# A change to a kernel

A Trainium2 kernel in Tile. Each change is traced through the code before it is run; then its result is given, and at the end why.

## The inputs

From the reference program:

~~~python
D_MODEL = 1024
BATCH = 1
SEQ = 256
DEPTH = 2
N_HEADS = 8
N_KV_HEADS = 2
HEAD_DIM = 64
ATTN_WIDTH = N_HEADS * HEAD_DIM
KV_WIDTH = N_KV_HEADS * HEAD_DIM
WINDOW = 128
ROT_DIM = HEAD_DIM // 4
ROPE_THETA = 500000.0
HGRN_HEADS = 4
HGRN_HEAD_DIM = 128
HGRN_WIDTH = HGRN_HEADS * HGRN_HEAD_DIM
CHUNK = 64
NORM_EPS = 1e-6
MASK_VALUE = -1e30
SPLITS = (ATTN_WIDTH, KV_WIDTH, KV_WIDTH, ATTN_WIDTH,
          HGRN_WIDTH, HGRN_WIDTH, HGRN_WIDTH, HGRN_WIDTH,
          D_MODEL, D_MODEL)
IN_WIDTH = 2 * ATTN_WIDTH + 2 * KV_WIDTH + 4 * HGRN_WIDTH + 2 * D_MODEL
N_MIXERS = 2
N_A = (DEPTH + 1) // 2
N_B = DEPTH // 2
A_HEADS = 16
A_QK_DIM = 64
A_V_DIM = 64
A_KV_RANK = 256
IDX_HEADS = 8
IDX_DIM = 64
TOPK_MAX = 256
A_SPLITS = [A_HEADS * A_QK_DIM,
            A_HEADS * A_QK_DIM + A_KV_RANK,
            A_HEADS * A_QK_DIM + A_KV_RANK + IDX_HEADS * IDX_DIM,
            A_HEADS * A_QK_DIM + A_KV_RANK + IDX_HEADS * IDX_DIM + IDX_DIM]
B_HEADS = 8
def setup_inputs(seed=0):
    out = dict(first_inputs(seed))
    for name, value in second_inputs(seed + 1).items():
        if name != "x":
            out[name + "_2"] = value
    return out
def setup_inputs(seed=0):
    import zlib
    import numpy as np
    out = dict(_drawn_inputs(seed))
    spreads = {}
    factors = {'norm_w': 3.656,
     'attn_sinks': 8.0,
     'hgrn_norm_w': 5.477,
     'lb_logits': 8.0,
     'ada_b_2': 3.616,
     'a_kv_norm_2': 8.0,
     'b_subln_2': 8.0}
    for name, (base, spread) in spreads.items():
        noise = np.random.default_rng([zlib.crc32(name.encode()), seed]).standard_normal(out[name].shape)
        drawn = base * np.exp(spread * noise) if base else spread * noise
        out[name] = __import__('jax').numpy.asarray(drawn.astype(out[name].dtype))
    for name, factor in factors.items():
        out[name] = (out[name] * factor).astype(out[name].dtype)
    return out
~~~

## The kernel

This version passes the check below. Parts that the changes do not touch are left out, as marked.

~~~python
import bisect
import math
from contextlib import ExitStack
import numpy as np
import concourse.bass as bass
import concourse.tile as tile
from concourse import mybir
from concourse._compat import with_exitstack
F32 = mybir.dt.float32
F32R = mybir.dt.float32r
I32 = mybir.dt.int32
AF = mybir.ActivationFunctionType
ALU = mybir.AluOpType
AX = mybir.AxisListType
P = 128
T = 256
D = 1024
KD = D // P
DEPTH = 2
NEG = -1e30
HOLD = 130.0
GAP = 10000.0
HOLDERS = ("V", "S")
LEAD = 300
CYCLIC = ("raw", "hi", "lo")
SLOTS = {"raw": 3, "hi": 5, "lo": 5, "s4": 20, "tmp": 4, "s2": 9, "s1": 5, "s16": 48, "bankA": 4, "bankB": 4}
TAKEN = -3e38
DN_ALPHA = (2 * DEPTH) ** 0.25
LAM_INIT = 0.8 - 0.6 * math.exp(-0.3 * 1)
LEVELS = (1, 2, 4, 8, 16, 32, 64)
C_ID = 0
C_WIN = C_ID + P
C_TRI = C_WIN + P
C_TREE = C_TRI + P
C_RST = C_TREE + 64 * len(LEVELS)
C_FREQ = C_RST + 64
C_HOT = C_FREQ + 8
C_ONE = C_HOT + 384
C_END = C_ONE + 1
# ... lines 40 to 48 left out
        lo = 2 * m * (r // m)
# ... lines 50 to 61 left out
class XT:
    def __init__(self, hi, lo):
        self.parts = hi, lo
    def at(self, part, k, s):
        t = self.parts[part]
        per = t[0].shape[1]
        return t[k // per][:, k % per, s]
    def blk(self, part, k0, n, s):
        t = self.parts[part]
        per = t[0].shape[1]
        return t[k0 // per][:, k0 % per:k0 % per + n, s]
class Logical:
    def __init__(self, plan, cls, shape, dtype, name):
        self.plan, self.cls, self.shape, self.dtype, self.name = plan, cls, tuple(shape), dtype, name
        self.seen = []
        self.users = []
        self.slot = None
        self.real = None
        self.whole = cls.startswith("bank")
        n = 1
        for s in self.shape[1:]:
            n *= s
        idx = np.arange(n).reshape(self.shape[1:])
        self.view = View(self, (0, self.shape[0]), idx, ())
class View:
    def __init__(self, root, parts, idx, steps):
        self.root, self.parts, self.idx, self.steps = root, parts, idx, steps
    @property
    def shape(self):
        return (self.parts[1] - self.parts[0],) + self.idx.shape
    def __getitem__(self, key):
        if not isinstance(key, tuple):
            key = (key,)
        p, rest = key[0], key[1:]
        a, b, _ = p.indices(self.parts[1] - self.parts[0])
        parts = (self.parts[0] + a, self.parts[0] + b)
        return View(self.root, parts, self.idx[rest] if rest else self.idx, self.steps + (("get", key),))
    def bitcast(self, dt):
        return View(self.root, self.parts, self.idx, self.steps + (("bitcast", dt),))
    def to_broadcast(self, shape):
        return View(self.root, self.parts, np.broadcast_to(self.idx, tuple(shape[1:])),
                    self.steps + (("to_broadcast", shape),))
    def rearrange(self, pattern, **sizes):
        left, right = (side.replace("(", " ( ").replace(")", " ) ").split()[1:] for side in pattern.split("->"))
        groups, cur, names = [], None, []
        for tok in left:
            if tok == "(":
                cur = []
            elif tok == ")":
                groups.append(cur)
                cur = None
            elif cur is not None:
                cur.append(tok)
            else:
                groups.append([tok])
        dims = []
        for g, size in zip(groups, self.idx.shape, strict=True):
            known = 1
            for n in g:
                known *= sizes.get(n, 1)
            for n in g:
                dims.append(sizes.get(n, size // known))
                names.append(n)
        out = self.idx.reshape(dims)
        order, merged, cur = [], [], None
        for tok in right:
            if tok == "(":
                cur = []
            elif tok == ")":
                merged.append(cur)
                cur = None
            else:
                order.append(names.index(tok))
                if cur is not None:
                    cur.append(tok)
                else:
                    merged.append([tok])
        out = out.transpose(order)
        size = dict(zip(names, dims))
        shape = []
        for g in merged:
            n = 1
            for t in g:
                n *= size[t]
            shape.append(n)
        return View(self.root, self.parts, out.reshape(shape), self.steps + (("rearrange", (pattern, sizes)),))
    def resolve(self):
        ap = self.root.real
        for kind, arg in self.steps:
            if kind == "get":
                ap = ap[arg]
            elif kind == "rearrange":
                ap = ap.rearrange(arg[0], **arg[1])
            elif kind == "raw":
                ap = arg(ap)
            else:
                ap = getattr(ap, kind)(arg)
        return ap
    def mask(self):
        flat = np.unique(self.idx)
        a, b = int(flat[0]), int(flat[-1]) + 1
        return (a, b, None if b - a == flat.size else flat)
def overlap(x, y):
    (p, m), (q, n) = x, y
    if p[0] >= q[1] or q[0] >= p[1] or m[0] >= n[1] or n[0] >= m[1]:
        return False
    if m[2] is None and n[2] is None:
        return True
    if m[2] is None:
        return bool(((n[2] >= m[0]) & (n[2] < m[1])).any())
    if n[2] is None:
        return bool(((m[2] >= n[0]) & (m[2] < n[1])).any())
    return bool(np.intersect1d(m[2], n[2], assume_unique=True).size)
def covers(x, y):
    (p, m), (q, n) = x, y
    if p[0] > q[0] or p[1] < q[1] or m[0] > n[0] or m[1] < n[1]:
        return False
    if m[2] is None:
        return True
    if n[2] is None:
        return False
    return m[2].size >= n[2].size and bool(np.isin(n[2], m[2], assume_unique=True).all())
# ... lines 184 to 186 left out
WAIT = {("S", "S"): 153.0, ("S", "V"): 142.0, ("S", "PE"): 271.0, ("S", "SP"): 80.0,
# ... lines 188 to 190 left out
class Plan:
    WINDOW, COLUMNS = 3413.333, 3060.0
    def __init__(self, slots):
        self.ops = []
        self.tiles = []
        self.slots = slots
        self.anchor = True
        self.names = {}
    def tile(self, cls, shape, dtype, name):
        n = self.names[name] = self.names.get(name, -1) + 1
        t = Logical(self, cls, shape, dtype, f"{name}_{n}")
        self.tiles.append(t)
        return t.view
# ... lines 204 to 233 left out
    def after(self, o, q):
        if q is not None and q is not o and q not in o.preds:
            o.preds.add(q)
            q.succs.append(o)
# ... lines 238 to 244 left out
        after = {}
# ... lines 246 to 259 left out
    def schedule(self, engines, table_cost=1283.0, hwdge=450.0, dma_first=1150.0):
        WINDOW, COLUMNS = self.WINDOW, self.COLUMNS
# ... lines 262 to 393 left out
    def emit(self, make):
        for o in self.order:
            for t in o.tiles:
                if t.real is None:
                    t.real = make(t)
            res = lambda v: v.resolve() if isinstance(v, View) else v
            o.call(*[res(v) for v in o.args], **{k: res(v) for k, v in o.kw.items()})
class Recorder:
    def __init__(self, plan, eng, real, cost):
        self._p, self._e, self._r, self._c = plan, eng, real, cost
# ... lines 404 to 418 left out
TABLES = {AF.Exp: "exp", AF.Sigmoid: "sigmoid", AF.Ln: "ln", AF.Sin: "sin"}
def free_size(v):
    n = 1
    for s in v.shape[1:]:
        n *= s
    return n
# ... lines 425 to 444 left out
def cost_scalar(name, args, kw):
    n = free_size(args[0])
    c = (51 if args[1].root.whole else 94) + n / 1.2
    c += 93 * ("accum_out" in kw) + 93 * sum(isinstance(kw.get(k), View) for k in ("scale", "bias"))
    return c, TABLES.get(args[2]), ""
def cost_tensor(name, args, kw):
    if name == "transpose":
        return 107.0, 256.0, "pe"
    n = free_size(args[2])
    share = args[1].shape[0] / 128.0
    if args[1].root.dtype == F32R:
        return 2 + max(n, 256) / 2.4, n * share, "pe"
    return 4 + max(4 * n, 512) / 2.4, 4 * n * share, "pe"
def cost_dma(name, args, kw):
    v = args[0] if isinstance(args[0], View) else args[1]
    run = min(x.shape[-1] for x in args if hasattr(x, "shape"))
    return free_size(v) * 4 * v.shape[0] / 360.0 * (2 if run < 128 else 1), None, "dma"
def raw_view(v, fn):
    return View(v.root, v.parts, v.idx, v.steps + (("raw", fn),))
def rows(ap, off, n, parts=P):
    return bass.AP(tensor=ap.tensor, offset=ap.offset + off, ap=[[0, parts], [1, n]])
def record(nc, plan, a, out, dbg):
    slots = plan.slots
    V = Recorder(plan, "V", nc.vector, cost_vector)
    S = Recorder(plan, "S", nc.scalar, cost_scalar)
    PE = Recorder(plan, "PE", nc.tensor, cost_tensor)
    SP = Recorder(plan, "SP", nc.sync, cost_dma)
    def fixed(shape, dt, name):
        cls = "fixed_" + name
        slots[cls] = 1
        return plan.tile(cls, shape, dt, name)
    def dram(shape, name):
        cls = "dram"
        slots[cls] = slots.get(cls, 0) + 1
        return plan.tile(cls, shape, F32, name)
    def big(name, dt=F32):
        return plan.tile("s4", [P, 1024], dt, name)
    def tmpE(name):
        return plan.tile("tmp", [P, 1024], F32, name)
    tmpW = tmpE
    def half(name, dt=F32):
        return plan.tile("s2", [P, 512], dt, name)
    def small(name, n=16, dt=F32):
        return plan.tile("s16" if n <= 16 else "s1", [P, n], dt, name)
    def bankA(name):
        return plan.tile("bankA", [P, 512], F32, name)
    def bankB(name):
        return plan.tile("bankB", [P, 512], F32, name)
    def tt(o, x, y, op):
        return V.tensor_tensor(o, x, y, op=op)
    def stt(o, x, s, y, op0, op1, **kw):
        return V.scalar_tensor_tensor(o, x, s, y, op0=op0, op1=op1, **kw)
    def ts(o, x, s1, s2_, op0, op1=None):
        if op1 is None:
            return V.tensor_scalar(o, x, s1, None, op0=op0)
        return V.tensor_scalar(o, x, s1, s2_, op0=op0, op1=op1)
    def act(o, x, f, **kw):
        return S.activation(o, x, f, **kw)
    def later_load(dst, src):
        q = plan.ops[max(0, len(plan.ops) - 1 - LEAD)]
        plan.after(SP.dma_start(dst, src), q)
    def mm(o, l, r, first, last=False):
        return PE.matmul(o, l, r, start=first, stop=last, skip_group_check=True)
    def dump(name, ap):
        if name in dbg:
            SP.dma_start(dbg[name], ap)
    MUL, ADD, SUB, MAX, MIN = ALU.mult, ALU.add, ALU.subtract, ALU.max, ALU.min
# ... lines 512 to 517 left out
    def wunit(src, k, n, name):
        raw = plan.tile("raw", [P, 2048], F32, "raw")
        rv = raw[:, :k * n].rearrange("p (k n) -> p k n", k=k)
        SP.dma_start(rv, src)
        return split(rv, k, n, name)
    def split(rv, k, n, name):
        per = 1024 // n
        outs = []
        for k0 in range(0, k, per):
            kk = min(per, k - k0)
            hi = plan.tile("hi", [P, 1024], F32R, "whi")
            lo = plan.tile("lo", [P, 1024], F32R, "wlo")
# ... lines 530 to 535 left out
    def wcols(w, nk, c0, n, name):
        wv = w.rearrange("(k p) n -> p k n", p=P)
        per = max(1, 2048 // n)
        res = []
        for k0 in range(0, nk, per):
            kk = min(per, nk - k0)
            res += wunit(wv[:, k0:k0 + kk, c0:c0 + n], kk, n, name)
            background(1)
        return res
    def mm3_tok(o, xT, k, tb, w, first, last):
        s = slice(tb * P, tb * P + P)
        mm(o, xT.at(0, k, s), w[0], first)
        mm(o, xT.at(0, k, s), w[1], False)
        mm(o, xT.at(1, k, s), w[0], False, last)
    def mm3_feat(o, wh, wl, xT, k, s, first, last):
        mm(o, wh, xT.at(0, k, s), first)
        mm(o, wh, xT.at(1, k, s), False)
        mm(o, wl, xT.at(0, k, s), False, last)
    def gemm_tok(xT, ws, n, evac):
        nk = len(ws)
        for tb in range(2):
            o = bankA("gt")
            for k in range(nk):
                mm3_tok(o[:, :n], xT, k, tb, ws[k], k == 0, k == nk - 1)
            evac(tb, o[:, :n])
    def gemm_feat(xT, ws, n, evac):
        nk = len(ws)
        for c in range(0, n // P, 2):
            o = bankA("gf").rearrange("p (c t) -> p c t", c=2)
            for cc in range(2):
                cs = slice((c + cc) * P, (c + cc + 1) * P)
                for k in range(nk):
                    mm3_feat(o[:, cc], ws[k][0][:, cs], ws[k][1][:, cs], xT, k, slice(0, T),
                             cc == 0 and k == 0, False)
            evac(c // 2, o)
    def gemm_out(w, xT, evac):
        acc = [[bankA("go") for _ in range(2)] for _ in range(2)]
        for kh in range(2):
            ws = [wunit(w.rearrange("(k p) n -> p k n", p=P)[:, 4 * kh:4 * kh + 4, 512 * ch:512 * ch + 512], 4, 512,
                        "wo") for ch in range(2)]
            background(2)
            for i in range(4):
                tb, ch = (i % 2, i // 2) if kh == 0 else (i // 2, i % 2)
                for k in range(4):
                    mm3_tok(acc[tb][ch], xT, 4 * kh + k, tb, ws[ch][k], kh == 0 and k == 0, kh == 1 and k == 3)
        for tb in range(2):
            evac(tb, acc[tb])
    def new_xT(name, nk=8):
        return XT(*([big(f"{name}{w}{i}", F32R).rearrange("p (k t) -> p k t", k=4) for i in range(nk // 4)]
                    for w in "hl"))
    def new_xT4(name):
        return new_xT(name, 4)
    def to_xT(src, xT, k0, tb, n=4, dst=None):
        o = bankB("tr").rearrange("p (k t) -> p k t", k=4)
        for j in range(n):
            PE.transpose(o[:, j], src[:, j * P:(j + 1) * P], ident)
        s = slice(tb * P, tb * P + P)
        put_xT(o[:, :n], xT, k0, n, s)
    def to_xT_affine(src, xT, k0, tb, A, B=None):
        o = bankB("tr").rearrange("p (k t) -> p k t", k=4)
        for j in range(4):
            PE.transpose(o[:, j], src[:, j * P:(j + 1) * P], ident)
        s = slice(tb * P, tb * P + P)
        hi, lo = (xT.blk(w, k0, 4, s) for w in (0, 1))
        if B is None:
            for j in range(4):
                act(hi[:, j], o[:, j], AF.Copy, scale=A[:, k0 + j:k0 + j + 1])
                stt(lo[:, j], o[:, j], A[:, k0 + j:k0 + j + 1], hi[:, j].bitcast(F32), MUL, SUB)
            return
        f = half("aff").rearrange("p (k t) -> p k t", k=4)
        for j in range(4):
            ts(f[:, j], o[:, j], A[:, k0 + j:k0 + j + 1], B[:, k0 + j:k0 + j + 1], MUL, ADD)
        act(hi, f, AF.Copy)
        tt(lo, f, hi.bitcast(F32), SUB)
    def put_xT(src, xT, k0, n, s):
        hi = xT.blk(0, k0, n, s)
        act(hi, src, AF.Copy)
        tt(xT.blk(1, k0, n, s), src, hi.bitcast(F32), SUB)
    def rsqrt(dst, ssq, n, scale, eps):
        v = small("rv", 8)[:, :n]
        y = small("ry", 8)[:, :n]
        t = small("rt", 8)[:, :n]
        b = small("rb", 8, I32)[:, :n]
        s26 = 2.0 ** 26
        ts(v, ssq, scale * s26, eps * s26, MUL, ADD)
        ts(b, v.bitcast(I32), 1, None, ALU.logical_shift_right)
        ts(y.bitcast(I32), b, -1.0, float(0xDF3759DF - 2 ** 32), MUL, ADD)
        for i, c in enumerate((3.0, 12.0, 768.0)):
            if n == 1:
                stt(t, y, v, y, MUL, MUL)
            else:
                tt(t, y, y, MUL)
                tt(t, t, v, MUL)
            stt(dst if i == 2 else y, t, c, y, SUB, MUL)
    pending = []
    def background(n):
        for _ in range(n):
            if pending:
                go = pending.pop(0)
                if go is not None:
                    go()
    def flush():
        while pending:
            background(1)
    xsrc = a["x"].rearrange("o (b p) d -> p (o b) d", p=P)
    SP.dma_start(x[:, 0], xsrc[:, 0])
    SP.dma_start(cst, a["consts"])
    SP.dma_start(x[:, 1], xsrc[:, 1])
    vec1, vec2 = half("vec1")[:, :P], half("vec2")[:, :P]
    VG, VB, VF, VC, VL, VN = 0, 32, 64, 72, 80, 88
    V.memset(vec1, 0.0)
    V.memset(vec2, 0.0)
    for r0, name, n in ((VG, "ln_g_2", 32), (VB, "ln_b_2", 32), (VF, "final_norm_w", 8), (VC, "c_2", 8),
                        (VL, "lb_logits", 8), (VN, "norm_w", 16)):
        s = a[name]
        SP.dma_start(vec1[r0:r0 + n], bass.AP(tensor=s.tensor, offset=s.offset, ap=[[P, n], [1, P]]))
    s = a["ada_b_2"]
    SP.dma_start(vec2[:96], bass.AP(tensor=s.tensor, offset=s.offset, ap=[[P, 96], [1, P]]))
    pos_i = fixed([P, 2], I32, "pos_i")
    SP.dma_start(pos_i, a["positions"].rearrange("o (b p) -> p (o b)", p=P))
    sinkr = fixed([P, 2, 8], F32, "sinkr")
    SP.dma_start(sinkr, rows(a["attn_sinks"], 0, 16).rearrange("p (l h) -> p l h", l=2))
# ... lines 658 to 682 left out
    CC = fixed([P, 2, 16], F32, "CC")
    SS = fixed([P, 2, 16], F32, "SS")
# ... lines 685 to 690 left out
    MAGIC = 1.5 * 2.0 ** 23
    for sh in (17, 6, 0):
# ... lines 693 to 703 left out
    act(hs, ang, AF.Sin, scale=0.5)
# ... lines 705 to 713 left out
    SH_T, SC_T, G_T, SH_C, SC_C, G_C = range(6)
    def ada_split(l, sp):
        accs = {}
        def unit(u):
            def go():
                raw = plan.tile("raw", [P, 2048], F32, "raw")
                rv = raw.rearrange("p (k n) -> p k n", k=2)
                wv = a["ada_w_2"][l].rearrange("(k p) n -> p k n", p=P)
                SP.dma_start(rv, wv[:, 2 * u:2 * u + 2, sp * D:(sp + 1) * D])
                if u == 0:
                    accs["a"] = big("acc")
                acc = accs["a"]
                for k in range(2):
                    kk = 2 * u + k
                    if kk == 0:
                        ts(acc, rv[:, k], sc_col[:, 0:1], None, MUL)
                    else:
                        stt(acc, rv[:, k], sc_col[:, kk:kk + 1], acc, MUL, ADD)
                if u == 3:
                    o = bankB("ad")
                    plan.anchor = False
                    for j in range(8):
                        PE.matmul(o[:, j:j + 1], acc[:, j * P:(j + 1) * P], one, start=j == 0, stop=True,
                                  skip_group_check=True)
                    plan.anchor = True
                    tt(modc[l][:, sp], o[:, :8], col2[:, l * 48 + sp * 8:l * 48 + sp * 8 + 8], ADD)
            return go
        return [unit(u) for u in range(4)]
    grow_d = [[dram([8, P], f"grow{l}{i}") for i in range(2)] for l in range(DEPTH)]
    affA = [fixed([P, 2, 8], F32, f"affA{l}") for l in range(DEPTH)]
    affB = [fixed([P, 2, 8], F32, f"affB{l}") for l in range(DEPTH)]
    def derive_aff(l, i):
        c = modc[l]
        sc, sh = (SC_T, SH_T) if i == 0 else (SC_C, SH_C)
        def go():
            if i == 0 and l == 0:
                stt(affA[l][:, i], c[:, sc], 1.0, col1[:, VF:VF + 8], ADD, MUL)
                V.tensor_copy(affB[l][:, i], c[:, sh])
                return
            n = 16 * l + 8 * i - 8 if i == 0 else 16 * l
            stt(affA[l][:, i], c[:, sc], 1.0, col1[:, VG + n:VG + n + 8], ADD, MUL)
            stt(affB[l][:, i], c[:, sc], 1.0, col1[:, VB + n:VB + n + 8], ADD, MUL)
            tt(affB[l][:, i], affB[l][:, i], c[:, sh], ADD)
        return go
    def derive_g(l, i):
        def go():
            d = small("gp1", 8)
            ts(d, modc[l][:, G_T if i == 0 else G_C], 1.0, None, ADD)
            o = bankB("dr")
            plan.anchor = False
            PE.transpose(o[:8, :P], d, ident)
            plan.anchor = True
            r = small("drow", P)
            V.tensor_copy(r[:8], o[:8, :P])
            SP.dma_start(grow_d[l][i], r[:8])
        return go
    def g_row(l, i):
        t = big("grow")
        later_load(t, raw_view(grow_d[l][i], lambda ap: bass.AP(tensor=ap.tensor, offset=ap.offset, ap=[[0, P], [1, D]])))
        return t
    def in_row(ap, off, name, n=D):
        t = big(name)
        later_load(t[:, :n], rows(ap, off, n))
        return t
    def ada(l, sps, then, spacing):
        us = [u for sp in sps for u in ada_split(l, sp)]
        for u in us:
            pending.extend([None] * spacing + [u])
        pending.extend(then)
    pending.extend([None] * 8)
    ada(0, (SC_T, SH_T), [derive_aff(0, 0)], 2)
    ada(0, (G_T,), [derive_g(0, 0)], 2)
    ada(0, (SC_C, SH_C), [derive_aff(0, 1)], 2)
    def softmax_group(banks, biases, nh, nk, den, nm, name, sink=None, pre=None):
        mx = small("mx")
        ps = []
        for j in range(2):
            s = half("sc" + name)
            sv = s[:, :nh * nk].rearrange("p (h k) -> p h k", h=nh)
            bv = banks[j][:, :nh * nk].rearrange("p (h k) -> p h k", h=nh)
            for i in range(nh):
                c = 2 * i + j
                V.tensor_tensor_reduce(sv[:, i], bv[:, i], biases(j, i), 1.0, -3.0e38, ADD, MAX, mx[:, c:c + 1])
            ps.append(sv)
        n = 2 * nh
        if sink is None:
            ts(nm[:, :n], mx[:, :n], -1.0, None, MUL)
        else:
            stt(nm[:, :n], mx[:, :n], -1.0, sink, MUL, MIN)
        for j in range(2):
            for i in range(nh):
                c = 2 * i + j
                act(ps[j][:, i], ps[j][:, i], AF.Exp, bias=nm[:, c:c + 1], accum_out=den[:, c:c + 1])
        return ps
# ... lines 808 to 823 left out
    def normed(tb):
        ssq = small("ssq", 8)
        h = tmpE("h")
        act(h, x[:, tb], AF.Square, accum_out=ssq[:, :1])
        rs = small("rs", 8)
        rsqrt(rs[:, :1], ssq[:, :1], 1, 1.0 / D, 1e-6)
        ts(h, x[:, tb], rs[:, :1], None, MUL)
        return h, rs
    def silu_tok(ws, xT, name):
        t = big(name)
        def evac(tb, o):
            d = t[:, tb * 512:(tb + 1) * 512]
            act(d, o, AF.Sigmoid)
            tt(d, d, o, MUL)
        gemm_tok(xT, ws, 512, evac)
        return t
    def first_layer(l):
# ... lines 841 to 843 left out
        xT = new_xT("hT")
        for tb in range(2):
            h, _ = normed(tb)
            for q in range(2):
                to_xT_affine(h[:, q * 512:(q + 1) * 512], xT, 4 * q, tb, col1[:, VN + 8 * l:VN + 8 * l + 8])
        vh = big("vh")
        def evac_v(tb, o):
            act(vh[:, tb * 512:(tb + 1) * 512], o, AF.Copy)
        gemm_tok(xT, wcols(w, KD, 2304, 512, "i"), 512, evac_v)
        kin, lf, qin = big("kin"), tmpW("lf"), big("qin")
        v4 = lambda t: t.rearrange("p (h t) -> p h t", h=4)
        def evac_f(c, o):
            d = slice(2 * c, 2 * c + 2)
            act(v4(lf)[:, d], o, AF.Sigmoid)
            act(v4(kin)[:, d], o, AF.Sigmoid, scale=-1.0)
            for h in range(2 * c, 2 * c + 2):
                ts(v4(lf)[:, h], v4(lf)[:, h], oml[:, l, h:h + 1], lb[:, l, h:h + 1], MUL, ADD)
                ts(v4(kin)[:, h], v4(kin)[:, h], oml[:, l, h:h + 1], None, MUL)
        gemm_feat(xT, wcols(w, KD, 1792, 512, "f"), 512, evac_f)
        def evac_q(c, o):
            d = slice(2 * c, 2 * c + 2)
            act(v4(qin)[:, d], o, AF.Sigmoid)
            tt(v4(qin)[:, d], v4(qin)[:, d], o, MUL)
        gemm_feat(xT, wcols(w, KD, 1280, 512, "q"), 512, evac_q)
        tiny = tmpE("tiny")
        BIG = 2.0 ** 80
# ... lines 870 to 881 left out
        AT = big("AT")
# ... lines 883 to 890 left out
        def pairs(t, m_):
            return t.rearrange("p (n two m) -> p n two m", two=2, m=m_)
        for li, m_ in enumerate(LEVELS):
            E = tmpE("E")
            W = tmpW("W")
# ... lines 896 to 917 left out
        E = tmpE("E")
        W = tmpW("W")
# ... lines 920 to 934 left out
        AX_ = half("AX")
# ... lines 936 to 941 left out
        for tb in range(2):
# ... lines 943 to 963 left out
        for tb in range(2):
            qkv.append(big("qkv"))
        wq = wcols(w, KD, 0, 512, "aq")
        def evac_aq(tb, o):
            act(qkv[tb][:, :512], o, AF.Copy, scale=0.125)
        gemm_tok(xT, wq, 512, evac_aq)
        def evac_kv(tb, o):
            act(qkv[tb][:, 512:768], o, AF.Copy)
# ... lines 972 to 975 left out
        for tb in range(2):
# ... lines 977 to 997 left out
        for tb in range(2):
# ... lines 999 to 1003 left out
            for p0, p1 in groups:
# ... lines 1005 to 1014 left out
                es = small("es", 8)
                tt(es[:, :2 * nh], nm[:, :2 * nh], nsink[:, hs_], SUB)
                act(es[:, :2 * nh], es[:, :2 * nh], AF.Exp)
                tt(es[:, :2 * nh], es[:, :2 * nh], den[:, :2 * nh], ADD)
                V.reciprocal(rden[:, hs_], es[:, :2 * nh])
                pT = transpose_probs(ps, nh, nk, "a")
                for c in range(2 * nh):
                    h = 2 * p0 + c
                    for kb in range(nk // P):
                        mm(o_ps[:, h * 64:(h + 1) * 64], pT[c, kb],
                           qkv[kb][:, 640 + 64 * (h // 4):704 + 64 * (h // 4)], firsto, kb == nk // P - 1)
                        firsto = False
            ao = half("ao")
            tt(ao.rearrange("p (h d) -> p h d", d=64), o_ps.rearrange("p (h d) -> p h d", d=64),
               rden[:, :, None].to_broadcast([P, 8, 64]), MUL)
            tt(ao, ao, zz[:, tb * 512:(tb + 1) * 512], MUL)
            dump(f"a{l}{tb}", ao)
            to_xT(ao, aT, 0, tb)
        mT = new_xT("mT")
        for ch in range(2):
            gates = []
            for gi, c0 in ((0, 3328), (1, 4352)):
                gt = big(f"gate{gi}").rearrange("p (c t) -> p c t", c=4)
                def evac_g(c, o):
                    act(gt[:, 2 * c:2 * c + 2], o, AF.Copy)
                gemm_feat(xT, wcols(w, KD, c0 + 512 * ch, 512, "gate"), 512, evac_g)
                act(gt, gt, AF.Sigmoid)
# ... lines 1042 to 1044 left out
            for c in range(2):
                banks = []
                for ws, xs in ((wa, aT), (wb, bT)):
                    o = bankA("up").rearrange("p (c t) -> p c t", c=2)
                    for cc in range(2):
                        cs = slice((2 * c + cc) * P, (2 * c + cc + 1) * P)
                        for k in range(4):
                            mm3_feat(o[:, cc], ws[k][0][:, cs], ws[k][1][:, cs], xs, k, slice(0, T),
# ... lines 1053 to 1060 left out
        def evac_o(tb, banks):
            for ch in range(2):
                xs = x[:, tb, 512 * ch:512 * ch + 512]
                tt(xs, xs, banks[ch], ADD)
        gemm_out(a["w_out"][l], mT, evac_o)
        dump(f"x{l}", x)
    def relative_bias():
        o = bankB("rb")
        q = plan.ops[-1]
        plan.after(PE.matmul(o[:16, :384], relx[:33], cst[:33, C_HOT:C_HOT + 384], start=True, stop=True), q)
        grow = half("grow")[:16, :384]
        V.tensor_copy(grow, o[:16, :384])
        skew = dram([16, P, 384], "skew")
        SP.dma_start(skew, grow[:, None, :].to_broadcast([16, P, 384]))
        return skew
    for l in range(DEPTH):
        first_layer(l)
        if l == 0:
            skew = relative_bias()
        if dbg.get("stop") == f"first{l}":
            return
    flush()
    tbias = [big(f"tbias{g}").rearrange("p (h k) -> p h k", h=4) for g in range(4)]
    for g in range(4):
        off = 4 * g * P * 384 + P - 1
        later_load(tbias[g], raw_view(skew, lambda ap, off=off: bass.AP(
            tensor=ap.tensor, offset=ap.offset + off, ap=[[383, P], [P * 384, 4], [1, 256]])))
    fw = in_row(a["final_norm_w"], 0, "fw")
    xT = new_xT("hT")
    for tb in range(2):
        h, rs = normed(tb)
        for q in range(2):
            to_xT_affine(h[:, q * 512:(q + 1) * 512], xT, 4 * q, tb, affA[0][:, 0], affB[0][:, 0])
        tt(x[:, tb], h, fw, MUL)
    dump("xf", x)
    def layer_norm(tb, banks, g1, gr, br, xT, A, B):
        t, h = tmpW("lnt"), tmpE("lnh")
        for q in range(2):
            s = slice(512 * q, 512 * q + 512)
            tt(t[:, s], banks[q], g1[:, s], MUL)
        sm = small("lsm", 8)
        stt(t, x[:, tb], DN_ALPHA, t, MUL, ADD, accum_out=sm[:, :1])
        ts(sm[:, 1:2], sm[:, :1], -1.0 / D, None, MUL)
        act(h, t, AF.Square, bias=sm[:, 1:2], accum_out=sm[:, 2:3])
        rs = small("rs", 8)
        rsqrt(rs[:, :1], sm[:, 2:3], 1, 1.0 / D, 1e-5)
        ts(t, t, sm[:, 1:2], rs[:, :1], ADD, MUL)
        if xT is not None:
            for q in range(2):
                to_xT_affine(t[:, q * 512:(q + 1) * 512], xT, 4 * q, tb, A, B)
        tt(t, t, gr, MUL)
        tt(x[:, tb], t, br, ADD)
    def out_proj(w, mT, l, xT):
        g1 = g_row(l, 0)
        gr, br = in_row(a["ln_g_2"], (2 * l) * D, "lng"), in_row(a["ln_b_2"], (2 * l) * D, "lnb")
        gemm_out(w, mT, lambda tb, banks: layer_norm(tb, banks, g1, gr, br, xT, affA[l][:, 1], affB[l][:, 1]))
    def mlp(l, xT, xT_next):
        last = l == DEPTH - 1
        acc = [[bankA("dn") for _ in range(2)] for _ in range(2)]
        w2v = a["mlp_w2_2"][l].rearrange("(k p) n -> p k n", p=P)
        for f in range(8):
            w1 = wcols(a["mlp_w1_2"][l], KD, 512 * f, 512, "w1")
            uT = new_xT4("uT")
            if f < 2:
                for tb in range(2):
                    o = bankB("uo")
                    for k in range(KD):
                        mm3_tok(o, xT, k, tb, w1[k], k == 0, k == KD - 1)
                    r = half("ur")
                    act(r, o, AF.Relu)
                    act(r, r, AF.Square)
                    to_xT(r, uT, 0, tb)
            else:
                for c in range(2):
                    o = bankB("uo").rearrange("p (c t) -> p c t", c=2)
                    for cc in range(2):
                        cs = slice((2 * c + cc) * P, (2 * c + cc + 1) * P)
                        for k in range(KD):
                            mm3_feat(o[:, cc], w1[k][0][:, cs], w1[k][1][:, cs], xT, k, slice(0, T),
                                     cc == 0 and k == 0, False)
                    r = half("ur").rearrange("p (c t) -> p c t", c=2)
                    act(r, o, AF.Relu)
                    act(r, r, AF.Square)
                    hi, lo = (uT.blk(w_, 2 * c, 2, slice(0, T)) for w_ in (0, 1))
                    V.tensor_copy(hi, r)
                    tt(lo, r, hi.bitcast(F32), SUB)
            w2 = []
            for k in range(0, 4, 2):
                w2 += wunit(w2v[:, 4 * f + k:4 * f + k + 2], 2, 1024, "w2")
                background(1)
            for tb in range(2):
                for ch in range(2):
                    for k in range(4):
                        cs = slice(512 * ch, 512 * ch + 512)
                        mm3_tok(acc[tb][ch], uT, k, tb, (w2[k][0][:, cs], w2[k][1][:, cs]),
                                f == 0 and k == 0, f == 7 and k == 3)
        g1 = g_row(l, 1)
        gr, br = in_row(a["ln_g_2"], (2 * l + 1) * D, "lng"), in_row(a["ln_b_2"], (2 * l + 1) * D, "lnb")
        A, B = (None, None) if last else (affA[l + 1][:, 0], affB[l + 1][:, 0])
        for tb in range(2):
            layer_norm(tb, acc[tb], g1, gr, br, xT_next, A, B)
    def dsa(xT, mT):
        w = a["a_w_in_2"][0]
        wv = w.rearrange("(k p) n -> p k n", p=P)
        kvn = in_row(a["a_kv_norm_2"], 0, "kvn", 256)
        cT = XT(*([half("cT" + w_, F32R).rearrange("p (k t) -> p k t", k=2)] for w_ in "hl"))
        ikT = half("ikT")[:, :T]
        iw = [small("iw", 8) for _ in range(2)]
        iscale = 8 ** -0.5 * 64 ** -0.5
        def evac_c(tb, o):
            ssq, rs = small("ssq", 8), small("rs", 8)
            ck = half("ck")
            ik = small("ik", P)
            act(ck[:, 256:], o[:, :256], AF.Square, accum_out=ssq[:, :1])
            act(ik.rearrange("p (e d) -> p e d", e=2), o[:, None, 256:320].to_broadcast([P, 2, 64]), AF.Copy)
            rsqrt(rs[:, :1], ssq[:, :1], 1, 1.0 / 256, 1e-5)
            stt(ck[:, :256], o[:, :256], rs[:, :1], kvn[:, :256], MUL, MUL)
            ts(iw[tb], o[:, 320:328], iscale, None, MUL)
            o2 = bankB("tc")
# ... lines 1180 to 1183 left out
        for k0 in (0, 4):
            raw = plan.tile("raw", [P, 2048], F32, "raw")
# ... lines 1186 to 1192 left out
        def evac_iq(tb, o):
            iq = half("iq")
            act(iq, o, AF.Copy)
            o2 = bankB("ti")
            for i in range(4):
                PE.transpose(o2[:, i * P:(i + 1) * P], iq[:, i * P:(i + 1) * P], ident)
            act(iqT[:, :, tb * P:(tb + 1) * P], o2.rearrange("p (i t) -> p i t", i=4), AF.Copy)
        gemm_tok(xT, wcols(w, KD, 1280, 512, "iq"), 512, evac_iq)
        selb = []
        for tb in range(2):
# ... lines 1203 to 1240 left out
        raw = plan.tile("raw", [P, 2048], F32, "raw")
        ukr = raw.rearrange("p (i r) -> p i r", i=8)
        SP.dma_start(ukr, uk)
        for q in range(2):
            wt = []
            for rc in range(2):
# ... lines 1247 to 1249 left out
                hi = plan.tile("hi", [P, 1024], F32R, "whi")[:, :512]
                lo = plan.tile("lo", [P, 1024], F32R, "wlo")[:, :512]
# ... lines 1252 to 1254 left out
            def evac_k(c, o):
                act(kT[q][:, 2 * c:2 * c + 2], o, AF.Copy)
# ... lines 1257 to 1259 left out
        raw = plan.tile("raw", [P, 2048], F32, "raw")
# ... lines 1261 to 1266 left out
            def evac_vv(tb, o):
                act(vt[tb][:, cs], o, AF.Copy)
# ... lines 1269 to 1271 left out
        for hg in range(2):
            def evac_q(c, o):
                act(qT[hg][:, 2 * c:2 * c + 2], o, AF.Copy, scale=0.125)
            gemm_feat(xT, wcols(w, KD, 512 * hg, 512, "dq"), 512, evac_q)
            for tb in range(2):
# ... lines 1277 to 1281 left out
                for p0 in range(0, 4, nh):
# ... lines 1283 to 1296 left out
                    den, nm = small("den"), small("nm")
                    ps = softmax_group(banks, lambda j, i: bs[j][:, i], nh, nk, den, nm, "d")
                    V.reciprocal(rden[:, 2 * p0:2 * p0 + 2 * nh], den[:, :2 * nh])
                    pT = transpose_probs(ps, nh, nk, "d")
                    for c in range(2 * nh):
                        h = 2 * p0 + c
                        hv = 8 * hg + h
                        for kb in range(nk // P):
                            mm(o_ps[:, h * 64:(h + 1) * 64], pT[c, kb], vt[kb][:, hv * 64:(hv + 1) * 64],
                               firsto, kb == nk // P - 1)
                            firsto = False
                ao = half("ao")
                tt(ao.rearrange("p (h d) -> p h d", d=64), o_ps.rearrange("p (h d) -> p h d", d=64),
                   rden[:, :, None].to_broadcast([P, 8, 64]), MUL)
                dump(f"dsa{tb}{hg}", ao)
                to_xT(ao, mT, 4 * hg, tb)
    def diff(xT, mT):
        w = a["b_w_in_2"][0]
        lr = small("lr", 256)
        later_load(lr, rows(a["b_lambda_2"], 0, 256))
        pr = small("lp", 256)
        l4 = lr.rearrange("p (m two d) -> p m two d", two=2, d=64)
        prv = pr[:, :P].rearrange("p (m d) -> p m d", d=64)
        tt(prv, l4[:, :, 0], l4[:, :, 1], MUL)
# ... lines 1321 to 1323 left out
        lam = small("lam", 8)
        tt(lam[:, :1], ls[:, 2:3], ls[:, 3:4], SUB)
        ts(lam[:, :1], lam[:, :1], LAM_INIT, None, ADD)
        sub = small("sub", P)
# ... lines 1328 to 1336 left out
            def evac_vv(tb, o):
                act(vt[tb][:, cs], o, AF.Copy)
            gemm_tok(xT, wcols(w, KD, 2048 + 512 * ch, 512, "bv"), 512, evac_vv)
        for hg in range(2):
            def evac_q(c, o):
                act(qT[hg][:, 2 * c:2 * c + 2], o, AF.Copy, scale=0.125)
            def evac_k(c, o):
                act(kT[hg][:, 2 * c:2 * c + 2], o, AF.Copy)
            gemm_feat(xT, wcols(w, KD, 512 * hg, 512, "bq"), 512, evac_q)
            gemm_feat(xT, wcols(w, KD, 1024 + 512 * hg, 512, "bk"), 512, evac_k)
            for tb in range(2):
# ... lines 1348 to 1351 left out
                for p0 in range(0, 4, nh):
# ... lines 1353 to 1372 left out
                    for n_, (i, kb) in enumerate(todo):
                        h = p0 + i
                        hv = 4 * hg + h
                        mm(o_ps[:, h * P:(h + 1) * P], pt[:, n_ * P:(n_ + 1) * P], vt[kb][:, hv * P:(hv + 1) * P],
                           firsto, kb == nk // P - 1)
                        firsto = False
                sq = half("sq")
                act(sq, o_ps, AF.Square)
                r4, rr = small("r4", 8), small("rr", 8)
                V.tensor_reduce(r4[:, :4], sq.rearrange("p (h d) -> p h d", h=4), AX.X, ADD)
                rsqrt(rr[:, :4], r4[:, :4], 4, 1.0 / P, 1e-5)
                ao = half("ao")
                av = ao.rearrange("p (h d) -> p h d", h=4)
                tt(av, o_ps.rearrange("p (h d) -> p h d", h=4), rr[:, :4, None].to_broadcast([P, 4, P]), MUL)
                tt(av, av, sub[:, None, :].to_broadcast([P, 4, P]), MUL)
                dump(f"diff{tb}{hg}", ao)
                to_xT(ao, mT, 4 * hg, tb)
    ada(0, (G_C,), [derive_g(0, 1)], 1)
    ada(1, (SC_T, SH_T), [derive_aff(1, 0)], 1)
    ada(1, (G_T,), [derive_g(1, 0)], 1)
    ada(1, (SC_C, SH_C), [derive_aff(1, 1)], 1)
    ada(1, (G_C,), [derive_g(1, 1)], 1)
    mT = new_xT("mT")
    dsa(xT, mT)
    if dbg.get("stop") == "dsa":
        return
    xT = new_xT("hT")
    out_proj(a["a_w_o_2"][0], mT, 0, xT)
# ... lines 1401 to 1404 left out
    mT = new_xT("hT")
    diff(xT2, mT)
    xT = new_xT("mT")
    out_proj(a["b_w_o_2"][0], mT, 1, xT)
    dump("xa1", x)
    mlp(1, xT, None)
    osrc = out.rearrange("o (b p) d -> p (o b) d", p=P)
    for tb in range(2):
        SP.dma_start(osrc[:, tb], x[:, tb])
@with_exitstack
def kernel_body(ctx: ExitStack, tc: tile.TileContext, a, out, dbg=None):
    nc = tc.nc
    plan = Plan(dict(SLOTS))
    record(nc, plan, a, out, dbg or {})
    plan.time = plan.schedule(("PE", "V", "S", "SP"))
    if dbg is not None:
        dbg["plan"] = plan
    sb = ctx.enter_context(tc.tile_pool(name="sb", bufs=1))
    ps = ctx.enter_context(tc.tile_pool(name="ps", bufs=1, space=bass.MemoryType.PSUM))
    dp = ctx.enter_context(tc.tile_pool(name="dp", bufs=1, space=bass.MemoryType.DRAM))
    ctx.enter_context(tc.manual_schedule())
    def make(t):
        pool = ps if t.whole else dp if t.cls == "dram" else sb
        tag = t.name if t.cls == "dram" else f"{t.cls}_{t.slot}"
        return pool.tile(list(t.shape), t.dtype, name=t.name, tag=tag, bufs=1)
    plan.emit(make)
_INS = ["x", "positions", "norm_w", "w_in", "attn_sinks", "hgrn_norm_w", "w_up_attn", "w_up_hgrn", "w_out",
# ... lines 1432 to 1434 left out
def kernel(**inputs):
# ... lines 1436 to 1442 left out
    for name in _INS + ["consts"]:
        arr = host_consts() if name == "consts" else _np.ascontiguousarray(inputs[name])
        arrays[f"in_{name}_dram"] = arr
        aps[name] = nc.dram_tensor(f"in_{name}_dram", arr.shape, _mybir.dt.from_np(arr.dtype),
                                   kind="ExternalInput").ap()
    out = nc.dram_tensor("out_0_dram", (1, T, D), _mybir.dt.float32, kind="ExternalOutput").ap()
# ... lines 1449 to 1453 left out
~~~

## The check

Each version is built for the chip and then run in the instruction-level simulator with its race detector on. The run must end, and the outputs must be finite and agree with the reference within bounds. A version can fail by a data race, a semaphore race, a deadlock, NaN or inf, wrong values, a read of memory that it has not written, or a refusal by the build. The simulator fills memory that was never written with NaN and refuses most reads of bytes that still belong to an earlier tile. Tile gives a tile its slot at its first write; tiles of one tag take their slots in the order in which the code first writes them, while other ready work may be reordered; a deadlock over slots is found when the kernel is built.

## Change 1, to the kernel above

~~~diff
--- before.py
+++ after.py
@@ -22,6 +22,8 @@
 GAP = 10000.0
 HOLDERS = ("V", "S")
 LEAD = 300
+ADA0, ADA1, ADA2 = 0, 1, (3, 3, 3, 3, 3)
+QUIET = (True, False, True, True)
 CYCLIC = ("raw", "hi", "lo")
 SLOTS = {"raw": 3, "hi": 5, "lo": 5, "s4": 20, "tmp": 4, "s2": 9, "s1": 5, "s16": 48, "bankA": 4, "bankB": 4}
 TAKEN = -3e38
@@ -597,14 +599,19 @@
             PE.transpose(o[:, j], src[:, j * P:(j + 1) * P], ident)
         s = slice(tb * P, tb * P + P)
         hi, lo = (xT.blk(w, k0, 4, s) for w in (0, 1))
-        if B is None:
-            for j in range(4):
-                act(hi[:, j], o[:, j], AF.Copy, scale=A[:, k0 + j:k0 + j + 1])
-                stt(lo[:, j], o[:, j], A[:, k0 + j:k0 + j + 1], hi[:, j].bitcast(F32), MUL, SUB)
-            return
         f = half("aff").rearrange("p (k t) -> p k t", k=4)
         for j in range(4):
-            ts(f[:, j], o[:, j], A[:, k0 + j:k0 + j + 1], B[:, k0 + j:k0 + j + 1], MUL, ADD)
+            sc = A[:, k0 + j:k0 + j + 1]
+            sh = None if B is None else B[:, k0 + j:k0 + j + 1]
+            if k0 == 0:
+                if B is None:
+                    ts(f[:, j], o[:, j], sc, None, MUL)
+                else:
+                    ts(f[:, j], o[:, j], sc, sh, MUL, ADD)
+            elif B is None:
+                act(f[:, j], o[:, j], AF.Copy, scale=sc)
+            else:
+                act(f[:, j], o[:, j], AF.Identity, scale=sc, bias=sh)
         act(hi, f, AF.Copy)
         tt(lo, f, hi.bitcast(F32), SUB)
     def put_xT(src, xT, k0, n, s):
@@ -628,15 +635,17 @@
                 tt(t, t, v, MUL)
             stt(dst if i == 2 else y, t, c, y, SUB, MUL)
     pending = []
-    def background(n):
+    quiet = [False]
+    derived = set()
+    def background(n, force=False):
         for _ in range(n):
-            if pending:
+            if pending and (force or not quiet[0]):
                 go = pending.pop(0)
                 if go is not None:
                     go()
-    def flush():
-        while pending:
-            background(1)
+    def need(what):
+        while what not in derived:
+            background(1, True)
     xsrc = a["x"].rearrange("o (b p) d -> p (o b) d", p=P)
     SP.dma_start(x[:, 0], xsrc[:, 0])
     SP.dma_start(cst, a["consts"])
@@ -746,6 +755,7 @@
         c = modc[l]
         sc, sh = (SC_T, SH_T) if i == 0 else (SC_C, SH_C)
         def go():
+            derived.add(("aff", l, i))
             if i == 0 and l == 0:
                 stt(affA[l][:, i], c[:, sc], 1.0, col1[:, VF:VF + 8], ADD, MUL)
                 V.tensor_copy(affB[l][:, i], c[:, sh])
@@ -757,6 +767,7 @@
         return go
     def derive_g(l, i):
         def go():
+            derived.add(("g", l, i))
             d = small("gp1", 8)
             ts(d, modc[l][:, G_T if i == 0 else G_C], 1.0, None, ADD)
             o = bankB("dr")
@@ -768,6 +779,7 @@
             SP.dma_start(grow_d[l][i], r[:8])
         return go
     def g_row(l, i):
+        need(("g", l, i))
         t = big("grow")
         later_load(t, raw_view(grow_d[l][i], lambda ap: bass.AP(tensor=ap.tensor, offset=ap.offset, ap=[[0, P], [1, D]])))
         return t
@@ -780,10 +792,10 @@
         for u in us:
             pending.extend([None] * spacing + [u])
         pending.extend(then)
-    pending.extend([None] * 8)
-    ada(0, (SC_T, SH_T), [derive_aff(0, 0)], 2)
-    ada(0, (G_T,), [derive_g(0, 0)], 2)
-    ada(0, (SC_C, SH_C), [derive_aff(0, 1)], 2)
+    pending.extend([None] * ADA0)
+    ada(0, (SC_T, SH_T), [derive_aff(0, 0)], ADA1)
+    ada(0, (G_T,), [derive_g(0, 0)], ADA1)
+    ada(0, (SC_C, SH_C), [derive_aff(0, 1)], ADA1)
     def softmax_group(banks, biases, nh, nk, den, nm, name, sink=None, pre=None):
         mx = small("mx")
         ps = []
@@ -850,6 +862,7 @@
         def evac_v(tb, o):
             act(vh[:, tb * 512:(tb + 1) * 512], o, AF.Copy)
         gemm_tok(xT, wcols(w, KD, 2304, 512, "i"), 512, evac_v)
+        quiet[0] = True
         kin, lf, qin = big("kin"), tmpW("lf"), big("qin")
         v4 = lambda t: t.rearrange("p (h t) -> p h t", h=4)
         def evac_f(c, o):
@@ -1030,6 +1043,7 @@
             tt(ao, ao, zz[:, tb * 512:(tb + 1) * 512], MUL)
             dump(f"a{l}{tb}", ao)
             to_xT(ao, aT, 0, tb)
+        quiet[0] = False
         mT = new_xT("mT")
         for ch in range(2):
             gates = []
@@ -1079,7 +1093,8 @@
             skew = relative_bias()
         if dbg.get("stop") == f"first{l}":
             return
-    flush()
+    quiet[0] = False
+    need(("aff", 0, 1))
     tbias = [big(f"tbias{g}").rearrange("p (h k) -> p h k", h=4) for g in range(4)]
     for g in range(4):
         off = 4 * g * P * 384 + P - 1
@@ -1095,26 +1110,46 @@
     dump("xf", x)
     def layer_norm(tb, banks, g1, gr, br, xT, A, B):
         t, h = tmpW("lnt"), tmpE("lnh")
-        for q in range(2):
-            s = slice(512 * q, 512 * q + 512)
+        sm = small("lsm")
+        col = lambda i: sm[:, i:i + 1]
+        halves = [slice(0, 512), slice(512, 1024)]
+        for q, s in enumerate(halves):
             tt(t[:, s], banks[q], g1[:, s], MUL)
-        sm = small("lsm", 8)
-        stt(t, x[:, tb], DN_ALPHA, t, MUL, ADD, accum_out=sm[:, :1])
-        ts(sm[:, 1:2], sm[:, :1], -1.0 / D, None, MUL)
-        act(h, t, AF.Square, bias=sm[:, 1:2], accum_out=sm[:, 2:3])
+            stt(t[:, s], x[:, tb, s], DN_ALPHA, t[:, s], MUL, ADD, accum_out=col(q))
+            if q == 0:
+                ts(col(2), col(0), -2.0 / D, None, MUL)
+            act(h[:, s], t[:, s], AF.Square, bias=col(2), accum_out=col(3 + q))
+        tt(col(5), col(0), col(1), ADD)
+        stt(col(7), col(5), -1.0 / D, col(2), MUL, SUB)
+        stt(col(8), col(7), -1.0, col(7), MUL, MUL)
+        ts(col(6), col(5), -1.0 / D, None, MUL)
+        tt(col(9), col(3), col(4), ADD)
+        stt(col(10), col(9), 1.0 / D, col(8), MUL, ADD)
         rs = small("rs", 8)
-        rsqrt(rs[:, :1], sm[:, 2:3], 1, 1.0 / D, 1e-5)
-        ts(t, t, sm[:, 1:2], rs[:, :1], ADD, MUL)
-        if xT is not None:
-            for q in range(2):
-                to_xT_affine(t[:, q * 512:(q + 1) * 512], xT, 4 * q, tb, A, B)
+        rsqrt(rs[:, :1], col(10), 1, 1.0, 1e-5)
+        if xT is None:
+            for s in halves:
+                stt(t[:, s], t[:, s], col(6), gr[:, s], ADD, MUL)
+                stt(x[:, tb, s], t[:, s], rs[:, :1], br[:, s], MUL, ADD)
+                SP.dma_start(out.rearrange("o (b p) d -> p (o b) d", p=P)[:, tb, s], x[:, tb, s])
+            return
+        for q, s in enumerate(halves):
+            if q == 0:
+                ts(t[:, s], t[:, s], col(6), rs[:, :1], ADD, MUL)
+            else:
+                tt(col(11), col(6), rs[:, :1], MUL)
+                act(t[:, s], t[:, s], AF.Identity, scale=rs[:, :1], bias=col(11))
+            to_xT_affine(t[:, s], xT, 4 * q, tb, A, B)
         tt(t, t, gr, MUL)
         tt(x[:, tb], t, br, ADD)
     def out_proj(w, mT, l, xT):
+        quiet[0] = QUIET[1 + 2 * l]
+        need(("aff", l, 1))
         g1 = g_row(l, 0)
         gr, br = in_row(a["ln_g_2"], (2 * l) * D, "lng"), in_row(a["ln_b_2"], (2 * l) * D, "lnb")
         gemm_out(w, mT, lambda tb, banks: layer_norm(tb, banks, g1, gr, br, xT, affA[l][:, 1], affB[l][:, 1]))
     def mlp(l, xT, xT_next):
+        quiet[0] = False
         last = l == DEPTH - 1
         acc = [[bankA("dn") for _ in range(2)] for _ in range(2)]
         w2v = a["mlp_w2_2"][l].rearrange("(k p) n -> p k n", p=P)
@@ -1154,12 +1189,15 @@
                         cs = slice(512 * ch, 512 * ch + 512)
                         mm3_tok(acc[tb][ch], uT, k, tb, (w2[k][0][:, cs], w2[k][1][:, cs]),
                                 f == 0 and k == 0, f == 7 and k == 3)
+        if not last:
+            need(("aff", l + 1, 0))
         g1 = g_row(l, 1)
         gr, br = in_row(a["ln_g_2"], (2 * l + 1) * D, "lng"), in_row(a["ln_b_2"], (2 * l + 1) * D, "lnb")
         A, B = (None, None) if last else (affA[l + 1][:, 0], affB[l + 1][:, 0])
         for tb in range(2):
             layer_norm(tb, acc[tb], g1, gr, br, xT_next, A, B)
     def dsa(xT, mT):
+        quiet[0] = QUIET[0]
         w = a["a_w_in_2"][0]
         wv = w.rearrange("(k p) n -> p k n", p=P)
         kvn = in_row(a["a_kv_norm_2"], 0, "kvn", 256)
@@ -1311,6 +1349,7 @@
                 dump(f"dsa{tb}{hg}", ao)
                 to_xT(ao, mT, 4 * hg, tb)
     def diff(xT, mT):
+        quiet[0] = QUIET[2]
         w = a["b_w_in_2"][0]
         lr = small("lr", 256)
         later_load(lr, rows(a["b_lambda_2"], 0, 256))
@@ -1387,11 +1426,10 @@
                 tt(av, av, sub[:, None, :].to_broadcast([P, 4, P]), MUL)
                 dump(f"diff{tb}{hg}", ao)
                 to_xT(ao, mT, 4 * hg, tb)
-    ada(0, (G_C,), [derive_g(0, 1)], 1)
-    ada(1, (SC_T, SH_T), [derive_aff(1, 0)], 1)
-    ada(1, (G_T,), [derive_g(1, 0)], 1)
-    ada(1, (SC_C, SH_C), [derive_aff(1, 1)], 1)
-    ada(1, (G_C,), [derive_g(1, 1)], 1)
+    for l, sps, then, spacing in ((0, (G_C,), derive_g(0, 1), ADA2[0]), (1, (SC_T, SH_T), derive_aff(1, 0), ADA2[1]),
+                                  (1, (G_T,), derive_g(1, 0), ADA2[2]), (1, (SC_C, SH_C), derive_aff(1, 1), ADA2[3]),
+                                  (1, (G_C,), derive_g(1, 1), ADA2[4])):
+        ada(l, sps, [then], spacing)
     mT = new_xT("mT")
     dsa(xT, mT)
     if dbg.get("stop") == "dsa":
@@ -1408,9 +1446,6 @@
     out_proj(a["b_w_o_2"][0], mT, 1, xT)
     dump("xa1", x)
     mlp(1, xT, None)
-    osrc = out.rearrange("o (b p) d -> p (o b) d", p=P)
-    for tb in range(2):
-        SP.dma_start(osrc[:, tb], x[:, tb])
 @with_exitstack
 def kernel_body(ctx: ExitStack, tc: tile.TileContext, a, out, dbg=None):
     nc = tc.nc
~~~

### Trace

**1. Hunks in order.**
- Constants `ADA0, ADA1, ADA2`, `QUIET`.
- `to_xT_affine`: one path through `f = half("aff")` (tag s2); k0 = 0 on Vector, k0 = 4 on Scalar (`Copy` or `Identity`).
- `background` gains `force` and `quiet`; `flush` goes; `need`, `derived` come.
- `derive_aff`, `derive_g` record themselves; `g_row` calls `need`.
- Initial `ada` spacing becomes 1 with no lead.
- `quiet` set in `first_layer`, `out_proj`, `mlp`, `dsa`, `diff`.
- `layer_norm` works on halves, with `small("lsm")` columns 0 to 11, and sends the final output itself.
- The closing output DMAs go.

**2. `to_xT_affine`.** Are the four branches the same function? k0 is 0 or 4 in every visible call, `4 * q`. With B None, f = o·A. With B, f = o·A + B, since ACTIVATE computes func(scale·in + bias), as the Trainium skill says. Each j writes 128 columns of f, so `act(hi, f, AF.Copy)` reads 512 written columns. `tt(lo, f, hi.bitcast(F32), SUB)` keeps the split of the old affine path. Scalar and Vector may read PSUM, and f is in SBUF. A and B columns are [P,1]. For the first layer, A is `col1[:, VN + 8 * l:...]`, 8 columns, and k0 + j reaches 7. Closed.

One extra s2 tile now lives in the first layer's affine calls. Its lifetime is a transpose to a `tt`, and these calls precede the core and the attention, so it does not stay beside the later halves.

**3. `need`: can it spin for ever at build?** `while what not in derived: background(1, True)` never ends if `pending` is empty. The initial queue holds aff(0,0), g(0,0), aff(0,1) in that order. `need(("aff", 0, 1))` therefore finds its entry, and the first two have been popped by then too, before `normed` uses `affA[0][:, 0]`. After that call the queue is empty. Before `dsa` the loop appends g(0,1), aff(1,0), g(1,0), aff(1,1), g(1,1).
- `out_proj(…, 0)`: aff(0,1), g(0,0) are already in `derived`.
- `mlp(0)`: aff(1,0), then g(0,1), queued before it.
- `out_proj(…, 1)`: aff(1,1), and g(1,0) ahead of it.
- `mlp(1)`: g(1,1).

Every name asked for is queued earlier. `force` overrides `quiet`. The loop ends every time.

**4. Counts in the queue.** Spacing 3 gives 4·4 = 16 entries per split. g(0,1) ends at 17, aff(1,0) at 50. `out_proj(0)` is not quiet, so `gemm_out` gives 2·2 = 4 ticks. `mlp(0)` gives (2 + 2)·8 = 32. That makes 36, and `need(("aff", 1, 0))` takes the other 14, before `layer_norm` reads `affA[1][:, 0]`. `diff` and `out_proj(1)` are quiet; the latter forces 16 + 1 + 32 + 1 = 50 entries before its DMA and GEMM. `mlp(1)` has 32 ticks for the remaining 17. All adaptive values are recorded before their readers, so the recorded read-after-write direction is right.

**5. Slots: does a half-done accumulator block s4?** `accs["a"] = big("acc")` lives from unit 0 to unit 3. In layer 0, "i" gives 2 ticks: a None, then unit 0. Quiet then holds one acc through the core and the attention. Printed tiles around the core: hT 4, vh, kin, qin, AT, acc, about 9 plus unseen ones. At the gates: hT 4, aT 2, bT 2, mT 4, gates 2, acc 1, so 15 of 20. The total in the partly hidden core cannot be formed; one acc is the growth, and the old queue of 8 + 60 + 3 = 71 entries also kept units going between those weights. For `dsa` and `diff`, the queue stops just after a `derive_aff` or is untouched, so no partial acc is held there and pressure falls.

In `mlp(0)`: xT 4, xT2 4, tbias 4, uT 2 to 4, acc 1, at most 17; the three row tiles come after the forced units are recorded. `raw` is used up within one unit, so its cyclic three slots move on. Unit 3 and `derive_g` take bankB, while `dn` holds the four bankA slots. The body of `schedule` is left out.

**6. `layer_norm` statistics.** Does the half-based variance match? S0 and S1 are col 0 and 1. Col 2 = -2/D·S0 = -S0/512 = -m0. Both `Square` calls use that bias, so col 3 + col 4 = Σ(t - m0)². Col 5 = S0 + S1. Col 7 = -m + m0. Col 8 = (col 7·-1)·col 7 = -(m - m0)². Col 6 = -m. Col 10 = Σ(t - m0)²/D - (m - m0)², the variance exactly. m0 is the first half's own mean, so cancellation is mild. `rsqrt(…, col(10), 1, 1.0, 1e-5)` formerly took the sum with scale 1/D; now scale 1.0 suits a mean.

Is any column read unwritten? Col 2 is written at q = 0 before both Squares; 3 and 4 by accumulators; 5 before 7 and 6; 7 before 8; 9 before 10; 11 just before its use. `small("lsm")` defaults to 16 columns, so 11 fits in tag s16.

Each new immediate multiply, SBUF column add and `accum_out` has a legal operand form. The same-engine reads of fresh columns need a semaphore, as the Trainium skill warns for Vector. The views name these columns of one tile, and Tile emits the waits from tile accesses.

**7. Normalising.** q = 0: (t + col 6)·rs on Vector. q = 1: Identity with scale rs and bias -m·rs, the same value. In place, each half is written only after its Square has read it; col 6 depends on col 1, but rs also depends on cols 3 and 4, so both Squares are complete first.

The final branch uses `stt(t, t, col(6), gr, ADD, MUL)` before rs: is the Square's read of t ordered? It is a tile write-after-read with different engines, which tracking must order; the recorder's dependency body is partly unseen, but in-place `ts(t, t, …)` after the Square had that same kind of hazard on the tile. Then t·rs + br equals the old value. x is overwritten after its residual read.

**8. Output.** `xT is None` only in `mlp(1)`, where `last` is true and `None` is passed. tb 0, 1 times halves gives four DMAs covering 2·1024 columns on all partitions. Each follows the `stt` that writes `x[:, tb, s]`. The removed DMAs wrote the same regions; nothing else writes `out`. The shapes [P,512] agree, and `cost_dma` picks `args[1]` as the View.

**9. Left-out callers.** `flush` has no printed caller left. Lines 1401 to 1404 are hidden and not guessed at.

**10. Weighing.** No fault follows from the printed lines. The riskiest new access is the affine read of `affA[1][:, 0]` after the quiet phases; `need(("aff", l + 1, 0))` closes it. The residue is slot pressure inside the hidden scheduler from an acc held across the quiet core. The forecast is a pass.

Verdict before the run: it passes the check (chance of passing: 83 in 100).

### Result

The version passed the check.

## Why change 1 passed

A near version read memory that it had not written, or went out of bounds:

~~~text
RuntimeError: Attempt to read data for sbuf tensor affA1_0_7592 (id: 1090) accessed memory that's uninitialized
~~~

From that version to this one:

~~~diff
--- before.py
+++ after.py
@@ -637,14 +637,14 @@
     pending = []
     quiet = [False]
-    def background(n):
+    derived = set()
+    def background(n, force=False):
         for _ in range(n):
-            if pending and not quiet[0]:
+            if pending and (force or not quiet[0]):
                 go = pending.pop(0)
                 if go is not None:
                     go()
-    def flush():
-        quiet[0] = False
-        while pending:
-            background(1)
+    def need(what):
+        while what not in derived:
+            background(1, True)
     xsrc = a["x"].rearrange("o (b p) d -> p (o b) d", p=P)
     SP.dma_start(x[:, 0], xsrc[:, 0])
@@ -756,4 +756,5 @@
         sc, sh = (SC_T, SH_T) if i == 0 else (SC_C, SH_C)
         def go():
+            derived.add(("aff", l, i))
             if i == 0 and l == 0:
                 stt(affA[l][:, i], c[:, sc], 1.0, col1[:, VF:VF + 8], ADD, MUL)
@@ -767,4 +768,5 @@
     def derive_g(l, i):
         def go():
+            derived.add(("g", l, i))
             d = small("gp1", 8)
             ts(d, modc[l][:, G_T if i == 0 else G_C], 1.0, None, ADD)
@@ -778,4 +780,5 @@
         return go
     def g_row(l, i):
+        need(("g", l, i))
         t = big("grow")
         later_load(t, raw_view(grow_d[l][i], lambda ap: bass.AP(tensor=ap.tensor, offset=ap.offset, ap=[[0, P], [1, D]])))
@@ -1091,5 +1094,6 @@
         if dbg.get("stop") == f"first{l}":
             return
-    flush()
+    quiet[0] = False
+    need(("aff", 0, 1))
     tbias = [big(f"tbias{g}").rearrange("p (h k) -> p h k", h=4) for g in range(4)]
     for g in range(4):
@@ -1141,4 +1145,5 @@
     def out_proj(w, mT, l, xT):
         quiet[0] = QUIET[1 + 2 * l]
+        need(("aff", l, 1))
         g1 = g_row(l, 0)
         gr, br = in_row(a["ln_g_2"], (2 * l) * D, "lng"), in_row(a["ln_b_2"], (2 * l) * D, "lnb")
@@ -1185,4 +1190,6 @@
                         mm3_tok(acc[tb][ch], uT, k, tb, (w2[k][0][:, cs], w2[k][1][:, cs]),
                                 f == 0 and k == 0, f == 7 and k == 3)
+        if not last:
+            need(("aff", l + 1, 0))
         g1 = g_row(l, 1)
         gr, br = in_row(a["ln_g_2"], (2 * l + 1) * D, "lng"), in_row(a["ln_b_2"], (2 * l + 1) * D, "lnb")
~~~

The order of recording is what could break. `layer_norm` in `mlp(0)` reads `affA[1][:, 0]`, but the writer, `derive_aff(1, 0)`, is recorded only when `background` pops it. With `quiet` on in `dsa`, its `background` calls pop nothing.

With `ADA2` at 3, g(0,1) takes 17 entries and aff(1,0) another 33, so its `go` is entry 50. Printed ticks before that read, taking `mlp(0)` to stand in the left-out lines, are 4 from `gemm_out` plus 32 from `mlp`, which is 36. Without more pops the reader is recorded 14 entries too early.

`need(("aff", l + 1, 0))` forces those 14, even under `quiet`, and `derived.add(("aff", l, i))` marks that the closure was popped, which ends the loop.

The near version had only `flush`, called before the `ada` loop ahead of `dsa` queued these units. Its message names `affA1_0_7592` as uninitialized, which fits; that the reader is the `mlp(0)` norm is likely, since the message names neither column nor instruction. The deciding rule comes from the code (an operation is recorded only when its closure runs) and the message (unwritten SBUF is refused).

On a chip. No chip run of this version is shown, and a pass in the simulator leaves that open.

The trace in hindsight. The forecast was right. Step 4 decided it: its 17, 50, 36 and 14 recount correctly, as do the 50 forced and 17 left before `mlp(1)`. Step 3 shows each `need` ends, and step 10 names a read of the tensor that the near version's message reports.

Two statements are false, without effect on the verdict. In step 3, `normed` does not use `affA[0][:, 0]`; the `to_xT_affine` calls after it do. In step 7, the likeness with the old in-place `ts(t, t, …)` fails: that one read `rs[:, :1]`, which is computed from the Square's sum, while the first `stt` of the final branch does not read `rs` and so needs the write-after-read order itself.

Step 4 takes the place of `mlp(0)` from left-out lines, and step 5's slot totals rest on the hidden core and the unseen scheduler. The pass settles that slot doubt for this build, and step 7's question whether the in-place write to `t` waits for the Square.

To carry over. When a change throttles or re-spaces a queue of deferred work, count the pops before each consumer against the producer's place in the queue, and look for a forced drain recorded ahead of that consumer.
